# A change to a kernel

A Trainium2 kernel in Tile. Each change is traced through the code before it is run; then its result is given, and at the end why.

## The inputs

From the reference program:

~~~python
D_MODEL = 1024
BATCH = 1
SEQ = 128
DEPTH = 2
DEC_BATCH = 1
DEC_SEQ = 512
PAST_LEN = 128
GRID_W = 64
EPS = 1e-6
H_Q = 8
H_KV = 2
HEAD_DIM = 128
ATTN_W = H_Q * HEAD_DIM
KV_W = H_KV * HEAD_DIM
ROPE_THETA = 10000.0
Q_BLOCK = 128
D_INNER = 2 * D_MODEL
SSM_HEAD_DIM = 64
SSM_HEADS = D_INNER // SSM_HEAD_DIM
SSM_GROUPS = 4
SSM_STATE = 128
SSM_CONV = 3
SSM_CHUNK = 128
CONV_CH = D_INNER + 2 * SSM_GROUPS * SSM_STATE
D_FF = 2816
FFN_CONV = 3
IN_SIZES = (ATTN_W, KV_W, KV_W, D_INNER, CONV_CH, 2 * SSM_HEADS, D_MODEL, D_MODEL)
IN_W = ATTN_W + 2 * KV_W + D_INNER + CONV_CH + 2 * SSM_HEADS + 2 * D_MODEL
kernel_name = 'hybrid_dit_gqa_ssd_convffn_step'
_drawn_inputs = setup_inputs
def setup_inputs(seed: int = 0) -> dict:
    key = jax.random.key(seed)
    ks = jax.random.split(key, 26)
    f32 = jnp.float32
    def nrm(k, shape, s):
        return jax.random.normal(k, shape, f32) * s
    dt0 = jnp.exp(jax.random.uniform(ks[14], (DEPTH, 2, SSM_HEADS), f32, math.log(1e-3), math.log(1e-1)))
    return {
        'x_prompt': nrm(ks[0], (BATCH, SEQ, D_MODEL), 1.0),
        'x_sample': nrm(ks[1], (DEC_BATCH, DEC_SEQ, D_MODEL), 1.0),
        'c': nrm(ks[2], (DEC_BATCH, D_MODEL), 1.0),
        'cache_k': nrm(ks[3], (DEC_BATCH, DEPTH, PAST_LEN, H_KV, HEAD_DIM), 1.0),
        'cache_v': nrm(ks[4], (DEC_BATCH, DEPTH, PAST_LEN, H_KV, HEAD_DIM), 1.0),
        'state_ssd': nrm(ks[5], (DEC_BATCH, DEPTH, 2, SSM_HEADS, SSM_HEAD_DIM, SSM_STATE), 0.5),
        'c_ctx': nrm(ks[6], (D_MODEL,), 1.0),
        'w_mod': nrm(ks[7], (DEPTH, D_MODEL, 6 * D_MODEL), D_MODEL ** -0.5),
        'b_mod': nrm(ks[8], (DEPTH, 6 * D_MODEL), 0.01),
        'w_in': nrm(ks[9], (DEPTH, D_MODEL, IN_W), D_MODEL ** -0.5),
        'q_norm': 1.0 + nrm(ks[10], (DEPTH, HEAD_DIM), 0.02),
        'k_norm': 1.0 + nrm(ks[11], (DEPTH, HEAD_DIM), 0.02),
        'conv_w': nrm(ks[12], (DEPTH, SSM_CONV, CONV_CH), SSM_CONV ** -0.5),
        'conv_b': nrm(ks[13], (DEPTH, CONV_CH), 0.01),
        'dt_bias': dt0 + jnp.log(-jnp.expm1(-dt0)),
        'a_log': jnp.log(jax.random.uniform(ks[15], (DEPTH, 2, SSM_HEADS), f32, 1.0, 16.0)),
        'd_skip': 1.0 + nrm(ks[16], (DEPTH, SSM_HEADS), 0.02),
        'ssd_norm': 1.0 + nrm(ks[17], (DEPTH, D_INNER), 0.02),
        'w_attn_o': nrm(ks[18], (DEPTH, ATTN_W, D_MODEL), ATTN_W ** -0.5),
        'w_ssd_o': nrm(ks[19], (DEPTH, D_INNER, D_MODEL), D_INNER ** -0.5),
        'w_out': nrm(ks[20], (DEPTH, D_MODEL, D_MODEL), D_MODEL ** -0.5),
        'w_up': nrm(ks[21], (DEPTH, D_MODEL, 2 * D_FF), D_MODEL ** -0.5),
        'ffn_conv_w': nrm(ks[22], (DEPTH, FFN_CONV, 2 * D_FF), FFN_CONV ** -0.5),
        'ffn_conv_b': nrm(ks[23], (DEPTH, 2 * D_FF), 0.01),
        'w_down': nrm(ks[24], (DEPTH, D_FF, D_MODEL), D_FF ** -0.5),
    }
def setup_inputs(seed=0):
    import zlib
    import numpy as np
    out = dict(_drawn_inputs(seed))
    spreads = {}
    factors = {'cache_k': 4.022,
     'cache_v': 3.617,
     'q_norm': 8.0,
     'k_norm': 2.805,
     'conv_b': 4.295,
     'd_skip': 8.0,
     'ssd_norm': 5.975,
     'ffn_conv_b': 6.792}
    for name, (base, spread) in spreads.items():
        noise = np.random.default_rng([zlib.crc32(name.encode()), seed]).standard_normal(out[name].shape)
        drawn = base * np.exp(spread * noise) if base else spread * noise
        out[name] = __import__('jax').numpy.asarray(drawn.astype(out[name].dtype))
    for name, factor in factors.items():
        out[name] = (out[name] * factor).astype(out[name].dtype)
    return out
~~~

## The kernel

This version passes the check below. Parts that the changes do not touch are left out, as marked.

~~~python
import numpy as np
import concourse.bass as bass
import concourse.tile as tile
from concourse import mybir
from concourse._compat import with_exitstack
F32 = mybir.dt.float32
F32R = mybir.dt.float32r
BF16 = mybir.dt.bfloat16
U8 = mybir.dt.uint8
AF = mybir.ActivationFunctionType
ALU = mybir.AluOpType
AX = mybir.AxisListType
PSUM = bass.MemoryType.PSUM
DRAM = bass.MemoryType.DRAM
DEPTH = 2
P = 128
NT = 5
TOK = 640
# ... lines 19 to 30 stand in the diff
SCALE = 128.0 ** -0.5
NFF = 22
C_Q, C_K, C_Z, C_X, C_B, C_C, C_DT, C_GA, C_GS = 0, 1024, 1536, 3584, 5632, 6144, 6656, 6720, 7744
def col(c):
    return 0 if c == 0 else 130 + (c - 1) * P
def _mask(dims, cache={}):
    m = cache.get(dims)
# ... lines 38 to 51 left out
class _Tile:
    def __init__(self, tag, bufs):
        self.tag, self.bufs = tag, bufs
# ... lines 55 to 65 left out
class Flow:
# ... lines 67 to 81 left out
    def tile(self, pool, shape, dt, tag, name, bufs=1, dram=False):
        t = pool.tile(list(shape), dt, tag=tag, name=name, bufs=bufs)
        rec = _Tile(None if dram else tag, bufs)
        self.tiles[t.tensor.name] = rec
        return t
    def _region(self, ap):
# ... lines 88 to 91 left out
        if t.tag is None:
            return t, 0, 1, ap.offset, ap.offset + sum(s * (n - 1) for s, n in dims) + 1
        ps, pn = dims[0]
        p0, f0 = divmod(ap.offset, ps)
        m = _mask(tuple(dims[1:])) << f0
        if ap.space == PSUM:
            m = sum(1 << b for b in range(ps // 512) if m >> (512 * b) & ((1 << 512) - 1))
# ... lines 99 to 113 left out
    def record(self, lane, fn, call, args, kw):
# ... lines 115 to 132 left out
        for a in outs:
# ... lines 134 to 138 left out
            for lst in (t.writes, t.reads):
                keep = []
# ... lines 141 to 196 left out
    def issue(self):
# ... lines 198 to 218 left out
        def offer(i):
            lane, _, _, _, touched, _ = ops[i]
# ... lines 221 to 238 left out
        while done < n:
# ... lines 240 to 253 left out
            while coming[e] and coming[e][0][0] <= tb:
                _, i = heapq.heappop(coming[e])
                heapq.heappush(avail[e], (self.RANK[e][ops[i][5]], i))
            _, i = heapq.heappop(avail[e])
            _, _, cost, _, touched, _ = ops[i]
# ... lines 259 to 274 left out
            else:
                if e == "pe":
                    while tb >= (tick + 1) * self.TICK:
# ... lines 278 to 309 left out
def hybrid_step_kernel(
    ctx, tc, x_prompt, x_sample, cond_lat, cache_k, cache_v, state_ssd, cond_ctx, w_mod, b_mod, w_in,
    q_norm, k_norm, conv_w, conv_b, dt_bias, a_log, d_skip, ssd_norm, w_attn_o, w_ssd_o, w_out, w_up,
    ffn_conv_w, ffn_conv_b, w_down, consts, y_p, y_s, new_k, new_v, new_s,
):
    nc = tc.nc
    flow = Flow(nc)
    act, dve, pe, pool, dma = flow.act, flow.dve, flow.pe, flow.pool, flow.dma
    kp = ctx.enter_context(tc.tile_pool(name="kp", bufs=1))
    wp = ctx.enter_context(tc.tile_pool(name="wp", bufs=3))
    slabs = ctx.enter_context(tc.tile_pool(name="slabs", bufs=1))
    tmp = ctx.enter_context(tc.tile_pool(name="tmp", bufs=1))
    smp = ctx.enter_context(tc.tile_pool(name="smp", bufs=4))
    pf = ctx.enter_context(tc.tile_pool(name="pf", bufs=3, space=PSUM))
    pp = ctx.enter_context(tc.tile_pool(name="pp", bufs=1, space=PSUM))
    p1 = ctx.enter_context(tc.tile_pool(name="p1", bufs=2, space=PSUM))
    pq = ctx.enter_context(tc.tile_pool(name="pq", bufs=1, space=PSUM))
    dr = ctx.enter_context(tc.tile_pool(name="dr", bufs=1, space=DRAM))
    uid = [0]
# ... lines 329 to 336 stand in the diff
        c = "f" if flow.cls == "f" else "d"
        return flow.tile(tmp, shape, dt, "tmp" + c, nm("tmp"), NTMP[c])
    def t2(shape=(P, 512), dt=F32):
        return cv(shape, dt)
    def sm(n, tag=None, bufs=4, dt=F32):
        tag = tag or f"sm{n}{flow.cls}"
        return flow.tile(smp, [P, n], dt, tag, nm("sm"), bufs)
    def keep(shape, dt, tag):
        return flow.tile(kp, shape, dt, tag, nm(tag), 1)
    def ps2():
        return flow.tile(pp, [P, 2, 512], F32, "pp", nm("pp"), 1)
    def ps1():
        if flow.cls == "f":
            return flow.tile(pq, [P, 512], F32, "pq", nm("pq"), 1)
        return flow.tile(p1, [P, 512], F32, "p1", nm("p1"), 2)
    def psf():
        return flow.tile(pf, [P, 512], F32, "pf", nm("pf"), 3)
    def scratch(name, shape, dt=F32):
        return flow.tile(dr, shape, dt, name, name, 1, dram=True)
    def mm(out, lhsT, rhs, start, stop):
        pe.matmul(out, lhsT=lhsT, rhs=rhs, start=start, stop=stop)
    def bc(ap, shape):
        return ap.to_broadcast(list(shape))
    cst = keep([P, 3 * P], F32, "cst")
    ident, trif, trib = cst[:, 0:P], cst[:, P:2 * P], cst[:, 2 * P:3 * P]
    mask = keep([P, P], U8, "mask")
    ones = keep([P, P], F32, "ones")
    dve.memset(ones, 1.0)
    neghalf = keep([P, 8], F32, "neghalf")
    dve.memset(neghalf, -0.5)
    pick = keep([P, 2, 2], F32R, "pick")
    def emit_consts():
# ... lines 369 to 373 left out
        for k in range(2):
            act.copy(pick[:, k, k:k + 1], ones[:, 0:1])
    cT = keep([P, 2, 8], F32, "cT")
    def emit_cond():
# ... lines 378 to 385 left out
        act.activation(ctan, pc[:, 0:16], AF.Tanh, scale=0.5)
        dve.tensor_scalar(craw, pc[:, 0:16], 0.5, None, ALU.mult)
        dve.scalar_tensor_tensor(cT.rearrange("p a b -> p (a b)"), ctan, 1.0, craw, ALU.add, ALU.mult)
    modrow, attn_s, x_s, bm_s, row_s, sz_s, tg_s, ga_s, pb_s, y_sc = [], [], [], [], [], [], [], [], [], []
    for l in range(DEPTH):
        modrow.append(scratch(f"modrow{l}", [2, 6144]))
        attn_s.append(scratch(f"attn{l}", [2, NT, P, 512]))
        x_s.append(scratch(f"xs{l}", [4, NT, P, 512]))
        bm_s.append(scratch(f"bm{l}", [4, P, 3, PADW]))
        row_s.append(scratch(f"row{l}", [4, NT, 2, 8, P]))
        sz_s.append(scratch(f"sz{l}", [4, NT, P, 512]))
        tg_s.append(scratch(f"tg{l}", [4, NT, P, 512]))
        ga_s.append(scratch(f"ga{l}", [2, NT, P, 512]))
        pb_s.append(scratch(f"pb{l}", [2, NT, P, 512]))
        y_sc.append(scratch(f"y{l}", [4, NT, P, 512]))
    xres = scratch("xres", [NT, 2, P, 512])
    def wraw(parts, wide):
        r = slabd([P, 2048]) if wide else flow.tile(wp, [P, 2048], F32, "wr", nm("wr"), 2)
        o = 0
        for ap in parts:
            a, b = ap.shape[1], ap.shape[2]
# ... lines 407 to 409 left out
    def wprep(parts, wide=False):
        if callable(parts):
            return parts()
        parts, scales = parts if isinstance(parts, tuple) else (parts, None)
        r, n = wraw(parts, wide) if wide != 2 else (None, 2048)
        hi = flow.tile(wp, [P, 2048], F32R, "wh", nm("wh"), 3)
        lo = flow.tile(wp, [P, 2048], F32R, "wl", nm("wl"), 3)
        if wide == 2:
            for j in range(4):
                o = slice(j * 512, j * 512 + 512)
# ... lines 420 to 423 left out
                act.copy(hi[:, o], t)
                dve.tensor_sub(lo[:, o], t, hi[:, o].bitcast(F32))
        elif scales is None:
            act.copy(hi[:, 0:n], r[:, 0:n])
            dve.tensor_sub(lo[:, 0:n], r[:, 0:n], hi[:, 0:n].bitcast(F32))
        else:
            for j, w in enumerate(scales()):
                o = slice(j * 512, j * 512 + 512)
                act.mul(hi[:, o], r[:, o], w)
                dve.scalar_tensor_tensor(lo[:, o], r[:, o], w, hi[:, o].bitcast(F32), ALU.mult, ALU.subtract)
        return hi, lo
    def w_feat(w, l, c0, n=256, k0=0, kn=8):
        return [w[l, k0 * P:(k0 + kn) * P, c0:c0 + n].rearrange("(k p) f -> p k f", p=P)]
    def w_tok(w, l, c0, k0, kn=4):
        return [w[l, k0 * P:(k0 + kn) * P, c0:c0 + 512].rearrange("(k p) f -> p k f", p=P)]
    def split(hi, lo, src):
        act.copy(hi, src)
        dve.tensor_sub(lo, src, hi.bitcast(F32))
    def tok_major(units, xT, ks):
        ps = psf()
        n = len(ks)
        for a, kt in enumerate(ks):
            uh, ul = units[a // 4]
            wh = uh[:, (a % 4) * 512:(a % 4) * 512 + 512]
            wl = ul[:, (a % 4) * 512:(a % 4) * 512 + 512]
            xh, xl = xT(0, kt), xT(1, kt)
            mm(ps, xh, wh, a == 0, False)
            mm(ps, xl, wh, False, False)
            mm(ps, xh, wl, False, a == n - 1)
# ... lines 453 to 472 stand in the diff
                    split(pieces[4 * i + 2 * r], pieces[4 * i + 2 * r + 1], t)
                tiles.append(lambda a, kt, i=i: pieces[4 * i + 2 * (kt // 4) + a][:, kt % 4, :])
        return tiles, load
    def feat_half(unit, cw, o, xT, n):
        ps = psf()[:, 0:n]
        uh, ul = unit
        for kt in range(8):
            wh = uh[:, kt * cw + o:kt * cw + o + P]
            wl = ul[:, kt * cw + o:kt * cw + o + P]
            xh, xl = xT(0, kt), xT(1, kt)
            mm(ps, wh, xh, kt == 0, False)
            mm(ps, wh, xl, False, False)
# ... lines 485 to 501 stand in the diff
        def raw(self, k):
            j, b = int(k[0]) - 1, int(k[1]) - 1
            return self.R[j][:, :, b * TH:b * TH + TH]
        def part(self, k, src=None):
            x = self.X[k]
            if k == "12":
                for i in range(2):
                    split(x[0][i], x[1][i], self.raw(k)[:, 2 * i:2 * i + 2])
# ... lines 510 to 528 stand in the diff
                return x[a][kt // 2][:, kt % 2, :] if isinstance(x, list) else x[:, a, kt % 4, :]
            return of
    class Sums:
        def __init__(self, parts):
            r, _ = wraw(parts, False)
            v = r.rearrange("p (j k i c) -> p j k i c", j=2, k=4, i=2)
            hl = [[flow.tile(wp, [P, 4, 4, P], F32R, n, nm(n), 3) for n in ("wh", "wl")] for _ in range(2)]
            def put(t, o, n, src):
                h, l = hl[t][0][:, o:o + n], hl[t][1][:, o:o + n]
                src = src if n > 1 else src.unsqueeze(1)
                split(h, l, src)
# ... lines 540 to 556 left out
    def product(ps, w, x, start):
        wh, wl = w
        for k in range(4):
            for j, (w, b) in enumerate(((wh, 0), (wh, 1), (wl, 0))):
# ... lines 561 to 564 left out
    def halves(raw):
        return (slice(0, P), raw[:, 1:P + 1]), (slice(P, TH), raw[:, P + 3:TH + 3])
    behind = []
    def catch_up():
        while behind:
            behind.pop(0)()
    def win_unit(W, X, bufs, taps, done):
        W, X = W.w, X.X
        a, c = psf()[:, 0:TH], psf()[:, 0:TH]
        flow.cls = "d"
        ta, tb = cv((P, 2, TH)), cv((P, 2, TH))
        b = flow.tile(p1, [P, 512], F32, "p1", nm("p1"), 2)[:, 0:TH]
        flow.cls = "f"
# ... lines 578 to 582 left out
        def conv(k, raw, cc):
            w0, w1, w2, bias = taps(k)
            act.activation(cc, raw[:, 1:COLS + 1], AF.Identity, scale=w1, bias=bias)
            conv_taps(raw, cc, w0, w2)
            done(k)
        product(a, W["a11"], X["11"], True)
        now(act.copy, p1c, a)
        product(c, W["s1"], X["t1"], True)
        now(act.copy, p5c, c)
        catch_up()
        product(a, W["s2"], X["t2"], False)
        now(act.copy, u2, a)
        product(b, W["a12"], X["21"], True)
        r0, c0 = bufs(0)
        for src, dst in halves(r0):
            now(dve.tensor_add, dst, p1c[:, src], b[:, src])
        product(c, W["s4"], X["22"], False)
        now(dve.tensor_add, r0[:, TH + 3:COLS + 1], u2, c)
        product(a, W["s3"], X["t3"], False)
        now(act.copy, u3, a)
        conv(0, r0, c0)
        def rest():
            product(a, W["a22"], X["t4"], False)
            r1, c1 = bufs(1)
            dve.scalar_tensor_tensor(r1[:, TH + 3:COLS + 1], u3, -1.0, p5c, ALU.mult, ALU.subtract)
# ... lines 608 to 610 left out
        behind.append(rest)
    def rstd_of(ss, n, scale, eps=EPS):
        pool.tensor_scalar(ss, ss, scale, eps, ALU.mult, ALU.add)
        pool.tensor_tensor(ss, ss, neghalf[:, 0:n], op=ALU.pow)
    def norm_x(xh, xns, junk):
# ... lines 616 to 621 left out
        for n in range(2):
            dve.tensor_scalar(xns[n], xh[n], ss, None, ALU.mult)
    def norm_T(xn, ps=None):
        ps = flow.tile(p1, [P, 512], F32, "p1", nm("p1"), 2) if ps is None else ps
        for k in range(4):
            pe.transpose(ps[:, k * P:(k + 1) * P], xn[:, k * P:(k + 1) * P], ident)
        return ps.rearrange("p (k t) -> p k t", k=4)
    def norm_mod(src, h, i, n, modT, hT, on_act):
        cnd = 1 if i == 0 else 0
        for k in range(4):
            sc = modT[:, cnd, 8 + 4 * n + k:9 + 4 * n + k]
            sh = modT[:, cnd, 4 * n + k:4 * n + k + 1]
            if on_act:
# ... lines 635 to 651 stand in the diff
        dma.dma_start(modrow[l][:, m * 512:(m + 1) * 512], br[0:2, :])
    def mw():
        return t2() if flow.cls == "m" else flow.tile(tmp, [P, 512], F32, "mw", nm("mw"), 1)
    def mod_bias(l, m):
        br = mw()
        dma.dma_start(br[0:2, :], bc(b_mod[l:l + 1, m * 512:(m + 1) * 512], [2, 512]))
        return br
    def mod_gen(l, m):
        acc = [flow.tile(tmp, [P, 512], F32, "macc", nm("macc"), 2) for _ in range(2)]
        for kt in range(8):
            w = mw()
            dma.dma_start(w, w_mod[l, kt * P:(kt + 1) * P, m * 512:(m + 1) * 512])
            for cnd in range(2):
                s = cT[:, cnd, kt:kt + 1]
                if kt == 0:
                    dve.tensor_scalar(acc[cnd], w, s, None, ALU.mult)
                else:
                    dve.scalar_tensor_tensor(acc[cnd], w, s, acc[cnd], ALU.mult, ALU.add)
            yield
        ps = ps1()
        for cnd in range(2):
            hi, lo = t2(dt=F32R), t2(dt=F32R)
            split(hi, lo, acc[cnd])
# ... lines 675 to 679 left out
    def beside(n=1):
        for _ in range(n):
            while side and next(side[0], 0) == 0:
                side.pop(0)
    def mod_T_first(ws):
        t = sm(32, "modT", 2).rearrange("p (a b) -> p a b", a=2)
        cs = sm(32, "modT", 2, F32R).rearrange("p (k r a) -> p k r a", k=8, r=2)
        split(cs[:, :, 0, :], cs[:, :, 1, :], cT.rearrange("p a k -> p k a"))
        for n in range(2):
            for m in range(2):
                us = ws[4 * n + 2 * m:4 * n + 2 * m + 2]
                ps = psf()
                for kt in range(8):
                    for r in range(2):
                        w = us[kt // 4][r][:, (kt % 4) * 512:(kt % 4) * 512 + 512]
                        mm(ps[0:4, :], cs[:, kt].rearrange("p r a -> p (r a)"), w, kt + r == 0, kt + r == 8)
                flow.cls = "d"
                rows = t2() if n else flow.tile(tmp, [P, 512], F32, "macc", nm("macc"), 2)
# ... lines 698 to 700 left out
                act.copy(rows[0:4, :], ps[0:4, :])
                pt = flow.tile(p1, [P, 512], F32, "p1", nm("p1"), 2)
# ... lines 703 to 705 left out
                dve.tensor_reduce(tv, pt[:, 0:24].rearrange("p (k r a) -> p a k r", k=4, r=3), AX.X, ALU.add)
# ... lines 707 to 709 left out
    def mod_T(l, which):
# ... lines 711 to 716 left out
        ps = ps1()
        pe.transpose(ps[:, 0:32], r[0:32, :], ident[0:32, 0:32])
        t = sm(32, "modT", 2).rearrange("p (a b) -> p a b", a=2)
        act.copy(t.rearrange("p a b -> p (a b)"), ps[:, 0:32])
        dve.tensor_scalar(t[:, :, 8:16], t[:, :, 8:16], 1.0, None, ALU.add)
        return t
    def gate_bc(l, which, n):
        res = []
        for cnd in range(2):
            g = t2()
            o = which * 3072 + 2048 + n * 512
            dma.dma_start(g, bc(modrow[l][cnd:cnd + 1, o:o + 512], [P, 512]))
            res.append(g)
        return res
# ... lines 731 to 744 stand in the diff
    def silu2(raw, cc):
        raw = raw[:, 0:COLS]
        act.activation(raw, cc, AF.Tanh)
        dve.scalar_tensor_tensor(cc, raw, 1.0, cc, ALU.add, ALU.mult)
    pending = []
    def later(fn):
        old = list(pending)
# ... lines 752 to 760 left out
    def add(specs, fn):
        items.append((specs, fn))
    def small_tables(l, S):
# ... lines 764 to 767 left out
        ps = ps1()
        pe.transpose(ps[:, 0:112], r[0:112, :], ident[0:112, 0:112])
        S["nw"] = keep([P, 16], F32, "nw")
        act.copy(S["nw"], ps[:, 96:112])
        S["cw"] = keep([P, 4, 24], F32, "cw")
# ... lines 773 to 779 left out
        ps = ps1()
        pe.transpose(ps[:, 0:88], ra[0:88, :], ident[0:88, 0:88])
        pe.transpose(ps[:, 88:176], rb[0:88, :], ident[0:88, 0:88])
        S["fw"] = keep([P, 4, 2, NFF], F32, "fw")
        v = ps[:, 0:176].rearrange("p (i a j) -> p i a j", i=4, a=2)
        act.copy(S["fw"].rearrange("p i a j -> p (i a j)"), ps[:, 0:176])
        S["dtb"] = keep([64, 1], F32, "dtb")
        dma.dma_start(S["dtb"], dt_bias[l].rearrange("d (h o) -> (d h) o", o=1))
        S["ea"] = keep([P, 64], F32, "ea")
        dma.dma_start(S["ea"], bc(a_log[l].rearrange("d h -> (d h)").unsqueeze(0), [P, 64]))
        act.activation(S["ea"], S["ea"], AF.Exp)
        S["dsk"] = keep([P, 32], F32, "dsk")
        dma.dma_start(S["dsk"], bc(d_skip[l:l + 1, :], [P, 32]))
    def rope_tables(l, S):
        rp = slabd([P, 20, P])
        S["rope"] = rp
        qs, kn = rp[:, 16, :], rp[:, 17, :]
        dma.dma_start(qs, bc(q_norm[l:l + 1, :], [P, P]))
        dma.dma_start(kn, bc(k_norm[l:l + 1, :], [P, P]))
        dve.tensor_scalar(qs, qs, SCALE, None, ALU.mult)
# ... lines 800 to 802 left out
        for a, w in ((0, qs), (1, kn)):
            dve.tensor_mul(rp[:, 8 * a:8 * a + 4, :], cs, bc(w.unsqueeze(1), [P, 4, P]))
# ... lines 805 to 811 left out
    Ss = [{} for _ in range(DEPTH)]
    def layer(l):
        S = Ss[l]
# ... lines 815 to 871 left out
                ps = tok_major(ws, tile_h(S["hT"], i), range(8))
# ... lines 873 to 882 left out
        def q_item(g):
            def fn(ws):
# ... lines 885 to 890 left out
                for i in range(NT):
                    ps = tok_major(ws, tile_h(S["hT"], i), range(8))
                    q = qk_normed(ps, 0, 4, i, 0)
                    pt = transpose_to(q, 4)
                    if i == 0:
                        act.copy(qc, pt)
                    else:
                        o = slice((i - 1) * P, i * P)
                        split(qT[0][:, :, o], qT[1][:, :, o], pt)
            return fn
        def attn_out(o, g, i):
            t = t2()
            act.copy(t, o)
            dma.dma_start(attn_s[l][g, i], t)
        def attn_gen(g):
# ... lines 906 to 912 left out
            dve.tensor_reduce(mx, sv, AX.X, ALU.max, negate=True)
            pr = t2((P, 4, P))
            for h in range(4):
                act.activation(pr[:, h, :], sv[:, h, :], AF.Exp, bias=mx[:, h:h + 1], accum_out=sums[:, h:h + 1])
            dve.reciprocal(sums, sums)
            dve.scalar_tensor_tensor(pr, pr, 0.5, bc(sums.unsqueeze(2), [P, 4, P]), ALU.mult, ALU.mult)
            pT = t2()
            act.copy(pT, transpose_to(pr, 4).rearrange("p h d -> p (h d)"))
# ... lines 921 to 924 left out
            for t in range(4):
                q0 = t * P
                pr = []
                for h in range(4):
                    pr.append(cv((P, TOK)))
# ... lines 930 to 938 left out
                    act.activation(
                        pr[h].rearrange("p (a b) -> p a b", a=2), s[:, :, 0:HT], AF.Exp,
                        bias=mx, accum_out=sums,
                    )
                    dve.reciprocal(sums, sums)
                    dve.tensor_scalar(pr[h], pr[h], sums, 0.5, ALU.mult, ALU.mult)
                    beside()
                o = ps1()
                for kt in range(NT):
                    pt = ps1()
                    for h in range(4):
                        pe.transpose(pt[:, h * P:(h + 1) * P], pr[h][:, kt * P:(kt + 1) * P], ident)
                    ph, pl = t2(dt=F32R), t2(dt=F32R)
                    split(ph, pl, pt)
                    vh = V[:, kt, g * P:(g + 1) * P]
                    vl = V[:, 5 + kt, g * P:(g + 1) * P]
                    mm(o, vh, ph, kt == 0, False)
                    mm(o, vh, pl, False, False)
                    mm(o, vl, ph, False, kt == NT - 1)
                    if kt % 2 == 0:
                        beside()
                attn_out(o, g, t + 1)
                yield
        def dt_item(ws):
# ... lines 963 to 971 stand in the diff
                pe.transpose(pt[:, c * 64:(c + 1) * 64], raw[0:64, col(c):col(c) + P], ident[0:64, 0:64])
# ... lines 973 to 982 stand in the diff
            act.copy(x, pt[:, 0:n])
            u = arr()
            act.activation(u, pt[:, 0:n], AF.Abs)
            act.activation(u, u, AF.Exp, scale=-1.0)
            s = arr()
            dve.tensor_scalar(s, u, 2.0, None, ALU.add)
# ... lines 989 to 992 left out
            dve.tensor_scalar(w, u, 1.0 / 19, None, ALU.mult)
            for d in (17, 15, 13, 11, 9, 7, 5, 3):
                dve.scalar_tensor_tensor(w, w, 1.0 / d, u, ALU.add, ALU.mult)
            dve.scalar_tensor_tensor(w, w, 1.0, s, ALU.add, ALU.mult)
            dve.tensor_scalar(w, w, 2.0, None, ALU.mult)
# ... lines 998 to 1003 left out
            dve.scalar_tensor_tensor(da, dt, -1.0, bc(S["ea"].unsqueeze(1), [P, NT, 64]), ALU.mult, ALU.mult)
            pc = ps1()
            pcv = pc[:, 0:n].rearrange("p (c d h) -> p c d h", c=NT, d=2)
            for d, tr in ((0, trif), (1, trib)):
                mm(pc[:, d * 160:(d + 1) * 160], tr, da[:, :, 32 * d:32 * d + 32], True, True)
# ... lines 1009 to 1011 left out
            for d in range(2):
                act.copy(cum[:, :, d, :], pc[:, d * 160:(d + 1) * 160].rearrange("p (c h) -> p c h", c=NT))
# ... lines 1014 to 1023 left out
            for c in range(NT):
                pr = ps1()
                mm(pr[0:64, 0:256], da[:, c, :], cst[:, P:3 * P], True, True)
                act.copy(rb[0:32, c, :], pr[0:32, 0:P])
                act.copy(rb[32:64, c, :], pr[32:64, P:2 * P])
# ... lines 1029 to 1033 left out
        def to_tok(cc, dst):
            for c0, n in ((0, 3), (3, 2)):
                pt = ps1()
                for c in range(n):
                    pe.transpose(pt[:, c * P:(c + 1) * P], cc[:, col(c0 + c):col(c0 + c) + P], ident)
                act.copy(dst[:, c0:c0 + n, :], pt[:, 0:n * P].rearrange("p (c f) -> p c f", c=n))
        def xbc_conv(unit, cw_, o, j):
            w = S["cw"]
            raw, cc = conv_bufs()
            for h in range(2):
                ps = feat_half(unit, cw_, o, part_h(S["hT"], h), HALF[h])
                conv_in(raw, cc, ps, h, w[:, 1, j:j + 1], w[:, 3, j:j + 1])
            conv_taps(raw, cc, w[:, 0, j:j + 1], w[:, 2, j:j + 1])
            silu2(raw, cc)
            return cc
        def x_item(g, u):
            def fn(ws):
                for a in range(2):
                    jj = 2 * u + a
                    cc = xbc_conv(ws[0], 256, a * P, 4 * g + jj)
                    def out(cc=cc, jj=jj):
                        st = cv((P, NT, P))
                        to_tok(cc, st)
# ... lines 1057 to 1059 left out
        def bc_item(g):
            def fn(ws):
                cc = xbc_conv(ws[0], P, 0, 16 + g)
                dma.dma_start(bm_s[l][g, :, 0, 0:COLS], cc)
                def out(cc=cc):
                    st = cv((P, NT, P))
                    to_tok(cc, st)
                    dma.dma_start(bm_s[l][g, :, 2, 0:TOK], st.rearrange("p c f -> p (c f)"))
                later(out)
                cc = xbc_conv((ws[0][0][:, 1024:2048], ws[0][1][:, 1024:2048]), P, 0, 20 + g)
                dma.dma_start(bm_s[l][g, :, 1, 0:COLS], cc)
                flush()
            return fn
        def z_item(g):
            def fn(ws):
                for i in range(NT):
                    ps = tok_major(ws, tile_h(S["hT"], i), range(8))
                    tz = t2()
                    act.activation(tz, ps, AF.Tanh, scale=0.5)
                    dve.scalar_tensor_tensor(tz, tz, 1.0, ps, ALU.add, ALU.mult)
                    dma.dma_start(sz_s[l][g, i], tz)
            return fn
        def gate_item(u):
            def fn(ws):
                for i in range(NT):
                    ps = tok_major(ws, tile_h(S["hT"], i), range(8))
                    tg = t2()
                    act.activation(tg, ps, AF.Tanh, scale=0.5)
# ... lines 1088 to 1093 left out
        def ssd_gen(g):
            hs = slice(8 * g, 8 * g + 8)
            def hd(t, c, d):
                return t[:, c, 32 * d + 8 * g:32 * d + 8 * g + 8]
            if g == 0:
                S["ssq"] = keep([P, NT, 4], F32, "ssq")
            def x_chunk(c):
# ... lines 1101 to 1107 stand in the diff
            Bf, Cf, Bt = raw[:, 0, :], raw[:, 1, :], raw[:, 2, 0:TOK].rearrange("p (c n) -> p c n", c=NT)
            pa, pb = ps1(), ps1()
            for c in range(NT):
                o = col(c)
                dst = pb[:, 0:P] if c == 0 else pa[:, (c - 1) * P:c * P]
                mm(dst, Bf[:, o:o + P], Cf[:, o:o + P], True, True)
            s = slice(0, COLS)
            act.copy(bm[:, 0, s], Cf[:, s])
            dve.tensor_sub(bm[:, 1, s], Cf[:, s], Bf[:, s])
            cb = cv((P, NT, P))
            act.copy(cb[:, 0, :], pb[:, 0:P])
            act.copy(cb[:, 1:5, :], pa.rearrange("p (c f) -> p c f", c=4))
            dg = cv((P, NT, P))
            cbd = sm(5)
            dve.tensor_mul(dg, cb, bc(ident.unsqueeze(1), [P, NT, P]))
            dve.tensor_reduce(cbd, dg, AX.X, ALU.add)
            e2 = sm(40, "e2", 2).rearrange("p (a b) -> p a b", a=NT)
            dve.tensor_mul(e2, S["dt"][:, :, 32 + 8 * g:40 + 8 * g], bc(cbd.unsqueeze(2), [P, NT, 8]))
            dve.tensor_add(e2, e2, bc(S["dsk"][:, hs].unsqueeze(1), [P, NT, 8]))
# ... lines 1127 to 1129 left out
            def xdd(x, c, d):
                t = t2((P, 8, 64))
                dve.tensor_mul(t, heads(x), bc(hd(S["dd"], c, d).unsqueeze(2), [P, 8, 64]))
                return t.rearrange("p h q -> p (h q)")
            x = x_chunk(0)
            for d in range(2):
# ... lines 1136 to 1140 left out
                act.copy(st, ps.rearrange("p (q n) -> p q n", q=4))
                dma.dma_start(new_s[0, l, d, hs].rearrange("(q t) p n -> (t p) q n", t=2), st)
            yield
            hb = slabd([P, 5, 512])
            def init(d, dst):
                t = t2((P, 4, P))
                dma.dma_start(t, state_ssd[0, l, d, hs].rearrange("(q t) p n -> (t p) q n", t=2))
                act.copy(dst, transpose_to(t, 4).rearrange("p h d -> p (h d)"))
            def advance(x, c, d, old, new):
# ... lines 1150 to 1152 left out
                dve.tensor_mul(
                    new.rearrange("p (h q) -> p h q", h=8), old.rearrange("p (h q) -> p h q", h=8),
                    bc(hd(S["et"], c, d).unsqueeze(2), [P, 8, 64]),
                )
                dve.tensor_add(new, new, ps)
# ... lines 1158 to 1163 left out
            def tail(c, y):
                pt = transpose_to(y.rearrange("p (k f) -> p k f", k=4), 4)
                t = t2((P, 4, P))
                act.copy(t, pt)
                dma.dma_start(y_sc[l][g, c], t.rearrange("p k t -> p (k t)"))
            put_off = None
            for c in range(NT):
                x = x_chunk(c)
                R = slabd([P, 2, 8, P])
# ... lines 1173 to 1235 left out
        def ssd_oA_item(n):
            def fn(ws):
                for i in range(NT):
                    ps = tok_major(ws, S["yA"][i], range(8))
                    t = t2()
                    act.copy(t, ps)
# ... lines 1242 to 1247 left out
        def ssd_oB_item(n):
            def fn(ws):
                if n == 0:
                    rs = sm(NT, "rs", 1)
                    S["rs"] = rs
                    dve.tensor_reduce(rs, S["ssq"], AX.X, ALU.add)
                    rstd_of(rs, NT, 1.0 / (4 * 2048))
                    dve.tensor_scalar(rs, rs, 0.25, None, ALU.mult)
                    S["mT"] = [[slabd([P, 4, TOK], F32R) for _ in range(2)] for _ in range(2)]
                mT = S["mT"]
                for i in range(NT):
# ... lines 1259 to 1262 left out
                    ps = tok_major(ws, S["yB"][i], range(8))
                    dve.tensor_add(pb, ps, pb)
                    dve.scalar_tensor_tensor(pb, tg, 1.0, pb, ALU.add, ALU.mult)
                    dve.scalar_tensor_tensor(ga, pb, S["rs"][:, i:i + 1], ga, ALU.mult, ALU.add)
                    def out(ga=ga, i=i):
                        pt = transpose_to(ga.rearrange("p (k t) -> p k t", k=4), 4)
                        o = slice(i * P, (i + 1) * P)
                        split(mT[0][n][:, :, o], mT[1][n][:, :, o], pt)
# ... lines 1271 to 1273 left out
        def x_update(i, n, ps, g, first, out=None):
# ... lines 1275 to 1280 left out
        def w_out_item(n):
            def fn(ws):
# ... lines 1283 to 1285 left out
                if n == 1:
                    S["h2"] = Blocks() if l in WIN else new_hT()
                for i in range(NT):
                    ps = tok_major(ws, tile_of(S["mT"], i * P), range(8))
                    x, t = x_update(i, n, ps, g, l == 0)
                    if n == 1:
                        norm_tile(x_load(i, 0, False), x, t, i, S["modT2"], S["h2"])
                        if l in WIN and i == 2:
                            S["h2"].part("11")
                            S["h2"].part("21")
                if l in WIN and n == 1:
                    S["h2"].part("12")
                    S["h2"].part("22")
# ... lines 1299 to 1310 stand in the diff
                    j = j0 + a
                    if h == 0:
                        bufs[a, s] = conv_bufs()
                    raw, cc = bufs[a, s]
                    if l in WIN:
                        ps = feat_half(ws[s], 256, a * P, S["h2"].cols(h), TH)
                        if h == 0:
                            for src, dst in halves(raw):
                                act.copy(dst, ps[:, src])
                        else:
                            act.copy(raw[:, TH + 3:COLS + 1], ps)
                            act.activation(
                                cc, raw[:, 1:COLS + 1], AF.Identity, scale=f[:, 1, s, j:j + 1], bias=f[:, 3, s, j:j + 1]
                            )
                    else:
                        ps = feat_half(ws[s], 256, a * P, part_h(S["h2"], h), HALF[h])
                        conv_in(raw, cc, ps, h, f[:, 1, s, j:j + 1], f[:, 3, s, j:j + 1])
                    if h == 1:
                        conv_taps(raw, cc, f[:, 0, s, j:j + 1], f[:, 2, s, j:j + 1])
                        gated(a, s)
                def gated(a, s):
                    if s == 1:
                        k = jl + a
# ... lines 1334 to 1340 stand in the diff
                if any(isinstance(w, Sums) for w in ws):
                    for s in range(2):
                        if isinstance(ws[s], Sums):
                            win_unit(
                                ws[s], S["h2"], lambda a, s=s: new(a, s),
                                lambda a, s=s: [f[:, r, s, j0 + a:j0 + a + 1] for r in range(4)],
                                lambda a, s=s: gated(a, s),
                            )
                        else:
# ... lines 1350 to 1352 left out
                                    catch_up()
                    return
                if p == 0 and jl == 0:
                    seq = [(a, s, h) for h in range(2) for a in range(2) for s in range(2)]
                else:
                    seq = [(a, s, h) for a in range(2) for s in range(2) for h in range(2)]
                for a, s, h in seq:
# ... lines 1360 to 1367 stand in the diff
                if last and n == 1 and l + 1 < DEPTH:
# ... lines 1369 to 1375 stand in the diff
                        out = y_p[0, :, s] if i == 0 else y_s[0, (i - 1) * P:i * P, s]
                    x, t = x_update(i, n, ps, g, False, out)
                    if last and n == 1 and l + 1 < DEPTH:
                        norm_tile(x_load(i, 0, False), x, t, i, state["modT1"], state["hT"])
            return fn
        def run_gen(key, make, n):
            def fn(_):
# ... lines 1383 to 1385 left out
                for _i in range(n):
                    next(S[key], None)
                flow.cls = "f"
            return fn
        def begin(ws):
            S["last"] = len(flow.ops) - 2
            S["hT"] = new_hT()
            xh = [x_load(0, n, True) for n in range(2)]
            norm_x(xh, xh, t2())
            for n, S["m1"] in enumerate(mod_T_first(ws)):
                norm_mod(norm_T(xh[n], ps1()), xh[n].rearrange("p (k t) -> p k t", k=4), 0, n, S["m1"], S["hT"], n == 0)
        begin.early = True
        def start(_):
            if l == 0:
                flow.hold = S["last"]
                for i in range(1, NT):
                    norm_tile(x_load(i, 0, True), x_load(i, 1, True), t2(), i, S["m1"], S["hT"])
                    if i == 1:
                        rope_tables(l, S)
                side.extend(mod_gen(0, m) for m in range(4, 10))
            else:
                S["hT"] = state["hT"]
        def mod_item(lw, m):
            def fn(_):
                flow.cls = "m"
                for _ in mod_gen(lw, m):
# ... lines 1412 to 1414 left out
        def mods_next(m):
            if l + 1 < DEPTH and m < 12:
                mod_item(l + 1, m)
        if l == 0:
            add([w_tok(w_mod, 0, 1024 * m + 512 * n, 4 * u) for n in range(2) for m in range(2) for u in range(2)], begin)
        add([], start)
        two = lambda w, c0: [w_tok(w, l, c0, 0), w_tok(w, l, c0, 4)]
        add(two(w_in, C_K), kv_item)
        if l == 0:
            add([], lambda _: (emit_consts(), small_tables(l, S)))
# ... lines 1425 to 1448 left out
        def w_norm(n, k0):
            return w_tok(w_ssd_o, l, 512 * n, k0), lambda: [S["nw"][:, k0 + j:k0 + j + 1] for j in range(4)]
        oa = [([w_norm(n, 0), w_norm(n, 4)], ssd_oA_item(n)) for n in range(2)]
        order = z + gt + ao + oa
        if l == 0:
            add([], lambda _: beside(100))
        ns = 4 * 8
        done = 0
        for k, it in enumerate(order):
# ... lines 1458 to 1461 left out
            while done < tgt:
                g = done // 8
                add([], run_gen(("ssd", g), lambda g=g: ssd_gen(g), 1))
                done += 1
        for n in range(2):
            add([w_norm(n, 8), w_norm(n, 12)], ssd_oB_item(n))
        for n in range(2):
            add(two2(l, n), w_out_item(n))
        mi = 0
# ... lines 1471 to 1492 stand in the diff
                    mi += 1
    def two2(l, n):
        return [w_tok(w_out, l, 512 * n, 0), w_tok(w_out, l, 512 * n, 4)]
    for l in range(DEPTH):
        layer(l)
    AHEAD = 2
    specs = [s for sp, _ in items for s in sp]
# ... lines 1500 to 1503 left out
    for sp, fn in items:
        want = min(len(specs), used + len(sp) + (0 if hasattr(fn, "early") else AHEAD))
        while nxt < want and nxt < used + max(3, len(sp)):
            ready.append(wprep(specs[nxt], (1, 1, 1, 1, 1, 0, 0, 2)[nxt] if nxt < 8 else 0))
            nxt += 1
        ws = ready[used:used + len(sp)]
        used += len(sp)
        fn(ws)
    with tc.manual_schedule():
        flow.issue()
_INS = [
    'x_prompt', 'x_sample', 'c', 'cache_k', 'cache_v', 'state_ssd', 'c_ctx', 'w_mod', 'b_mod', 'w_in', 'q_norm',
    'k_norm', 'conv_w', 'conv_b', 'dt_bias', 'a_log', 'd_skip', 'ssd_norm', 'w_attn_o', 'w_ssd_o', 'w_out', 'w_up',
    'ffn_conv_w', 'ffn_conv_b', 'w_down',
# ... lines 1518 to 1527 left out
    after = (i[:, None] > i[None, :]).astype(np.float32)
# ... lines 1529 to 1541 left out
def kernel(**inputs):
# ... lines 1543 to 1547 left out
    for name, a in ins:
        a = np.ascontiguousarray(a)
        arrays[f"in_{name}_dram"] = a
        args.append(nc.dram_tensor(f"in_{name}_dram", a.shape, mybir.dt.from_np(a.dtype), kind="ExternalInput").ap())
    for i, (shape, dtype) in enumerate(_OUTS):
        dt = mybir.dt.from_np(np.dtype(dtype))
        args.append(nc.dram_tensor(f"out_{i}_dram", shape, dt, kind="ExternalOutput").ap())
# ... lines 1555 to 1558 left out
~~~

## The check

Each version is built for the chip and then run in the instruction-level simulator with its race detector on. The run must end, and the outputs must be finite and agree with the reference within bounds. A version can fail by a data race, a semaphore race, a deadlock, NaN or inf, wrong values, a read of memory that it has not written, or a refusal by the build. The simulator fills memory that was never written with NaN and refuses most reads of bytes that still belong to an earlier tile. Tile gives a tile its slot at its first write; tiles of one tag take their slots in the order in which the code first writes them, while other ready work may be reordered; a deadlock over slots is found when the kernel is built.

## Change 1, to the kernel above

~~~diff
--- before.py
+++ after.py
@@ -19,12 +19,14 @@
 HT = 320
 COLS = 642
 PADW = 644
-HALF = (256, 384)
+HALF = (386, 256)
+HOFF = (0, 386)
 DM = 1024
 EPS = 1e-6
-NSLABD = 7
+NSLABD = 6
 WIN = (1,)
 WINS = (0,)
+CH = [(6, 6, 6, 4) if l in WIN else (8, 8, 6) for l in range(DEPTH)]
 TH = 320
 NACT = 4
 NTMP = {"f": 7, "d": 7}
@@ -329,8 +331,8 @@
     def nm(s):
         uid[0] += 1
         return f"{s}_{uid[0]}"
-    def slab(shape, dt=F32):
-        return flow.tile(slabs, shape, dt, "slab", nm("slab"), 4)
+    def slab(h, shape, dt=F32):
+        return flow.tile(slabs, shape, dt, f"slab{h}", nm("slab"), 2)
     def slabd(shape, dt=F32):
         return flow.tile(slabs, shape, dt, "slabd", nm("slab"), NSLABD)
     def cv(shape=(P, PADW), dt=F32):
@@ -453,20 +455,21 @@
         return ps
     def tile_of(qT, c0):
         return lambda a, kt: qT[a][kt // 4][:, kt % 4, c0:c0 + P]
+    def part(i):
+        return (0, col(i)) if i < 3 else (1, col(i) - HOFF[1])
     def tile_h(hT, i):
-        return lambda a, kt: hT[a][kt // 4][:, kt % 4, i * P:(i + 1) * P]
-    def padded(t, b, o=0):
-        if b == 0:
-            return t[:, o:o + 2 * P + 4].rearrange("p (a t) -> p a t", a=2)[:, :, 0:P]
-        return t[:, o + col(2):o + COLS].rearrange("p (a t) -> p a t", a=3)
+        h, o = part(i)
+        return lambda a, kt: hT[a][h][:, kt, o:o + P]
     def tok_load(src, q0):
         pieces = []
         tiles = []
         def load(n):
             for _ in range(n):
                 i = len(tiles)
-                t = (slab if i < 4 else slabd)([P, 4, 4, P], F32R)
-                pieces.extend(t[:, j] for j in range(4))
+                while len(pieces) < 4 * i + 4:
+                    h, k = (0, 6) if len(pieces) < 12 else (1, 4)
+                    t = slab(h, [P, k, 4, P], F32R)
+                    pieces.extend(t[:, j] for j in range(k))
                 for r in range(2):
                     t = t2((P, 4, P))
                     dma.dma_start(t.rearrange("p k t -> p (k t)"), src[q0 + r, i])
@@ -485,17 +488,18 @@
             mm(ps, wl, xh, False, kt == 7)
         return ps
     def part_h(hT, b):
-        o = slice(0, HALF[0]) if b == 0 else slice(HALF[0], TOK)
-        return lambda a, kt: hT[a][kt // 4][:, kt % 4, o]
+        return lambda a, kt: hT[a][b][:, kt, :]
     def new_hT():
         res = []
         for _ in range(2):
-            res.append([slab([P, 4, TOK], F32R) for _ in range(2)])
+            pair = [slab(h, [P, 8, HALF[h]], F32R) for h in range(2)]
+            pool.memset(pair[0][:, :, P:P + 2].bitcast(F32), 0.0)
+            res.append(pair)
         return res
     class Blocks:
         def __init__(self):
             self.R = [slabd([P, 4, TOK]) for _ in range(2)]
-            self.X = {k: slab([P, 2, 4, TH], F32R) for k in ("11", "21", "22")}
+            self.X = {k: slab(h, [P, 2, 4, TH], F32R) for k, h in (("11", 0), ("21", 0), ("22", 1))}
             flow.cls = "d"
             self.X["12"] = [[t2((P, 2, TH), F32R) for _ in range(2)] for _ in range(2)]
             flow.cls = "f"
@@ -510,19 +514,18 @@
                 return
             split(x[:, 0], x[:, 1], self.raw(k) if src is None else src)
         def sums(self):
-            tr = slabd([P, 2, 4, TH])
             for k in ("t1", "t2", "t3"):
                 self.X[k] = slabd([P, 2, 4, TH], F32R)
-            self.X["t4"] = slab([P, 2, 4, TH], F32R)
-            dve.tensor_sub(tr[:, 0], self.raw("11"), self.raw("12"))
-            self.part("t1", tr[:, 0])
-            dve.scalar_tensor_tensor(tr[:, 1], tr[:, 0], -1.0, self.raw("22"), ALU.mult, ALU.subtract)
-            self.part("t2", tr[:, 1])
-            t3, t4 = self.raw("12"), self.raw("21")
-            dve.tensor_sub(t3, self.raw("22"), t3)
-            self.part("t3", t3)
-            dve.scalar_tensor_tensor(t4, tr[:, 1], -1.0, t4, ALU.mult, ALU.subtract)
-            self.part("t4", t4)
+            self.X["t4"] = slab(1, [P, 2, 4, TH], F32R)
+            b11, b12, b21, b22 = (self.raw(k) for k in ("11", "12", "21", "22"))
+            dve.tensor_sub(b11, b11, b12)
+            self.part("t1", b11)
+            dve.tensor_sub(b12, b22, b12)
+            self.part("t3", b12)
+            dve.scalar_tensor_tensor(b22, b11, -1.0, b22, ALU.mult, ALU.subtract)
+            self.part("t2", b22)
+            dve.scalar_tensor_tensor(b21, b22, -1.0, b21, ALU.mult, ALU.subtract)
+            self.part("t4", b21)
         def cols(self, b):
             def of(a, kt):
                 x = self.X[f"{kt // 4 + 1}{b + 1}"]
@@ -635,17 +638,18 @@
                 act.activation(h[:, k, :], src[:, k, :], AF.Identity, scale=sc, bias=sh)
             else:
                 dve.tensor_scalar(h[:, k, :], src[:, k, :], sc, sh, ALU.mult, ALU.add)
-        if not isinstance(hT, Blocks):
-            o = slice(i * P, (i + 1) * P)
-            split(hT[0][n][:, :, o], hT[1][n][:, :, o], h)
+        if isinstance(hT, Blocks):
+            return
+        b, o = part(i)
+        ks = slice(4 * n, 4 * n + 4)
+        split(hT[0][b][:, ks, o:o + P], hT[1][b][:, ks, o:o + P], h)
     def norm_tile(x0, x1, t, i, modT, hT):
         xns = [x0, t]
         norm_x([x0, x1], xns, t)
         for n in range(2):
+            h = xns[n].rearrange("p (k t) -> p k t", k=4)
             if isinstance(hT, Blocks):
                 h = hT.R[n][:, :, i * P:(i + 1) * P]
-            else:
-                h = xns[n].rearrange("p (k t) -> p k t", k=4)
             norm_mod(norm_T(xns[n]), h, i, n, modT, hT, n == 0)
     def mod_rows(l, m, ps, br):
         dve.tensor_add(br[0:2, :], ps[0:2, :], br[0:2, :])
@@ -731,14 +735,12 @@
     def conv_bufs():
         raw, cc = cv()[:, 0:COLS + 2], cv()[:, 0:COLS]
         pool.memset(raw[:, 0:1], 0.0)
-        pool.memset(raw[:, P + 1:P + 3], 0.0)
-        pool.memset(cc[:, P:P + 2], 0.0)
         pool.memset(raw[:, COLS + 1:COLS + 2], 0.0)
         return raw, cc
     def conv_in(raw, cc, ps, h, w1, b):
-        ps = ps.rearrange("p (a t) -> p a t", t=P)
-        act.activation(padded(cc, h), ps, AF.Identity, scale=w1, bias=b)
-        act.copy(padded(raw, h, 1), ps)
+        o = HOFF[h]
+        act.activation(cc[:, o:o + HALF[h]], ps, AF.Identity, scale=w1, bias=b)
+        act.copy(raw[:, 1 + o:1 + o + HALF[h]], ps)
     def conv_taps(raw, cc, w0, w2):
         dve.scalar_tensor_tensor(cc, raw[:, 0:COLS], w0, cc, ALU.mult, ALU.add)
         dve.scalar_tensor_tensor(cc, raw[:, 2:2 + COLS], w2, cc, ALU.mult, ALU.add)
@@ -963,9 +965,7 @@
             raw = cv()
             for h in range(2):
                 ps = feat_half(ws[0], P, 0, part_h(S["hT"], h), HALF[h])
-                act.activation(
-                    padded(raw[0:64], h), ps[0:64].rearrange("p (a t) -> p a t", t=P), AF.Identity, bias=S["dtb"]
-                )
+                act.activation(raw[0:64, HOFF[h]:HOFF[h] + HALF[h]], ps[0:64, :], AF.Identity, bias=S["dtb"])
             flow.cls = "d"
             pt = ps1()
             for c in range(NT):
@@ -973,10 +973,8 @@
             n = NT * 64
             def arr():
                 return t2()[:, 0:n]
-            kar = slabd([P, 5, NT, 64])
-            kn = iter(range(5))
             def karr(tag):
-                return kar[:, next(kn)]
+                return keep([P, NT, 64], F32, tag)
             def fl(t):
                 return t.rearrange("p a b -> p (a b)")
             x = arr()
@@ -1101,7 +1099,7 @@
                 t = t2()
                 dma.dma_start(t, x_s[l][g, c])
                 return t
-            bm = slabd([P, 4, COLS], F32R)
+            bm = slabd([P, 4, PADW], F32R)
             raw = bm.bitcast(F32)
             dma.dma_start(raw[:, 0:2, 0:COLS], bm_s[l][g, :, 0:2, 0:COLS])
             dma.dma_start(raw[:, 2, 0:TOK], bm_s[l][g, :, 2, 0:TOK])
@@ -1299,12 +1297,19 @@
                     S["h2"].sums()
             return fn
         def up_item(p, jl):
-            j0 = 8 * p + jl
+            j0 = sum(CH[l][:p]) + jl
             def fn(ws):
                 if jl == 0:
-                    nq = 2 if 8 * p + 4 < NFF else 1
-                    S["g", p] = [[slabd([P, 4, COLS], F32R) for _ in range(nq)] for _ in range(2)]
-                gs = S["g", p]
+                    if l in WIN:
+                        S["g", p] = [slabd([P, 2, 2, COLS], F32R) for _ in range(CH[l][p] // 2)]
+                    else:
+                        nq = 2 if CH[l][p] > 4 else 1
+                        S["g", p] = [[slabd([P, 4, PADW], F32R) for _ in range(nq)] for _ in range(2)]
+                gp = S["g", p]
+                def gs(a, k):
+                    if l in WIN:
+                        return gp[k // 2][:, a, k % 2:k % 2 + 1]
+                    return gp[a][k // 4][:, k % 4:k % 4 + 1]
                 f = S["fw"]
                 bufs = {}
                 def half(a, s, h):
@@ -1334,7 +1339,7 @@
                         (raw, cc), cu = bufs[a, 1], bufs[a, 0][1]
                         act.activation(raw[:, 0:COLS], cc, AF.Silu)
                         dve.tensor_mul(cc, raw[:, 0:COLS], cu)
-                        split(gs[0][k // 4][:, k % 4, :], gs[1][k // 4][:, k % 4, :], cc)
+                        split(gs(0, k)[:, :, 0:COLS], gs(1, k)[:, :, 0:COLS], cc.unsqueeze(1))
                 def new(a, s):
                     bufs[a, s] = conv_bufs()
                     return bufs[a, s]
@@ -1360,8 +1365,13 @@
                     half(a, s, h)
             return fn
         def down_item(p, n):
-            ks = range(min(8, NFF - 8 * p))
-            last = 8 * p + 8 >= NFF
+            ks = range(CH[l][p])
+            last = p == len(CH[l]) - 1
+            def g_of(i):
+                gp = S["g", p]
+                if l in WIN:
+                    return lambda a, kt: gp[kt // 2][:, a, kt % 2, col(i):col(i) + P]
+                return tile_of(gp, col(i))
             def fn(ws):
                 catch_up()
                 g = gate_bc(l, 1, n)
@@ -1369,7 +1379,7 @@
                     state["modT1"] = mod_T(l + 1, 0)
                     state["hT"] = new_hT()
                 for i in range(NT):
-                    ps = tok_major(ws, tile_of(S["g", p], col(i)), ks)
+                    ps = tok_major(ws, g_of(i), ks)
                     out = None
                     if last and l + 1 == DEPTH:
                         s = slice(n * 512, n * 512 + 512)
@@ -1471,22 +1481,22 @@
         if l == 0:
             mod_item(0, 10)
             mod_item(0, 11)
-        for p in range(3):
-            nk = min(8, NFF - 8 * p)
+        for p, nk in enumerate(CH[l]):
+            k0 = sum(CH[l][:p])
             for jl in range(0, nk, 2):
-                j = 8 * p + jl
+                j = k0 + jl
                 us = [w_feat(w_up, l, P * j, 256), w_feat(w_up, l, P * (NFF + j), 256)]
                 if l in WIN and p + jl > 0:
                     us = [(lambda u=u: Sums(u)) if s in WINS else u for s, u in enumerate(us)]
                 add(us, up_item(p, jl))
                 mods_next(mi)
                 mi += 1
-            if p == 2:
+            if p == len(CH[l]) - 1:
                 mods_next(mi)
                 if l + 1 < DEPTH:
                     add([], lambda _: (small_tables(l + 1, Ss[l + 1]), rope_tables(l + 1, Ss[l + 1])))
             for n in range(2):
-                specs = [w_tok(w_down, l, 512 * n, 8 * p + k, min(4, nk - k)) for k in range(0, nk, 4)]
+                specs = [w_tok(w_down, l, 512 * n, k0 + k, min(4, nk - k)) for k in range(0, nk, 4)]
                 add(specs, down_item(p, n))
                 if p < 2:
                     mods_next(mi)
~~~

### Trace

1. The hunks in order.
- Constants: `HALF` becomes (386, 256), with `HOFF` (0, 386); `NSLABD` goes 7 to 6; `CH` gives (8,8,6) for layer 0 and (6,6,6,4) for layer 1.
- `slab`: tag "slab" with 4 slots becomes "slab0" and "slab1" with 2 each.
- `tile_h`, `part`: hT is indexed by column half; `padded` goes. `tok_load` packs 6, 6, 4, 4 pieces.
- `part_h`, `new_hT`: halves are [P,8,386] and [P,8,256], with a Pool memset of columns 128:130 of half 0.
- `Blocks`: X tiles move to the new tags; `sums` works in place in R and drops `tr`.
- `norm_mod`: writes through `part(i)` unless hT is a `Blocks`; `norm_tile`: only the choice of `h` is reordered.
- `conv_bufs`: loses the memsets of `raw[:, P + 1:P + 3]` and `cc[:, P:P + 2]`. `conv_in` writes contiguous ranges.
- `dt_item`: contiguous write; `karr` becomes `keep`.
- `bm`: width 644. `up_item`, `down_item` and the layer loop: chunks by `CH`, with a new gate tile shape.

2. Column geometry. `col` gives 0, 130, 258, 386, 514. `part(2)` is (0, 258), ending at 386, the width of half 0. `part(3)` is (1, 0) and `part(4)` is (1, 128), ending at 256. 386 + 256 = 642 = COLS. Columns 128 and 129 of half 0 are written by the memset, for both the hi and lo tiles. The matmul output is 386 fp32, 1544 bytes, inside a 2 KiB bank, the limit in the Trainium skill's PSUM page. Everything `part_h` reads has a writer.

3. `conv_in` in layer 0. The matmul over zero columns gives zeros in ps[128:130]. `act.copy(raw[:, 1 + o:1 + o + HALF[h]], ps)` then writes raw[1:387] and raw[387:643], so raw[129:131] is zero without the old memset. cc[0:386] and cc[386:642] are written whole; the pads hold bias, are finite, and no `col(...)` slice reads them. For callers that pass through `conv_in`, the removed memsets are replaced.

4. `dt_item`: raw[0:64] is written over 0:642, and the transposes read `col(c):col(c) + P`. Closed. The five `karr` tiles move to kp; their tags are in omitted lines, so distinctness cannot be read.

5. `tok_load`. i=0: list 0, a slab0 tile of 6 pieces. i=1: 6 < 8, a second slab0 tile, 12 pieces. i=2: 12 suffices. i=3: slab1, 16. i=4: slab1, 20. Two of each tag, equal to its slots. Tile 1 straddles both slab0 tiles, so a following load of tile 0 must wait for the old tile 1's reader as well. Could that lock up? The reader is a matmul with three "pf" slots, and `issue` picks from heaps of ready work, so a waiting split does not stop PE. No cycle appears in the printed lines.

6. slabd at 6 slots. `mT` takes 4 and `Blocks.R` 2, which is 6. After `mT` is read, t1, t2, t3 join R for 5. Chunk 0 in layer 1 takes 3 tiles of [P,2,2,642] with t1 to t3, making 6, once R is dead; R's last read is in `sums`. Chunk p+1 is first written after `down_item(p)` in code order. Layer 0 uses 4 plus one rope tile. Closed for the printed lines; attention's allocations are omitted.

7. Space. slab was 4 × 10240 = 40960 and is now 2 × 12352 + 2 × 10240 = 45184. slabd was 7 × 10272 = 71904 and is now 6 × 10304 = 61824. kp gains up to 5 × 1280 = 6400. The net is +544 bytes; the full total cannot be formed.

8. `sums` algebra. b11 becomes 11−12. t3 = 22−12 is formed before b22 is overwritten. b22 becomes −(b11) − 22, the old `tr[:, 1]`. b21 becomes −b22 − 21, the old t4. `part("12")` and `part("22")` read R earlier in the code. Equal to before.

9. Gate tiles. `gs(0, k)[:, :, 0:COLS]` is [P,1,642], matched by `cc.unsqueeze(1)`. `g_of` reads gp[kt // 2][:, a, kt % 2] for kt 0 to 5, all written by k 0 to 5. In layer 1 the chunk bases are 0, 6, 12, 18, and the chunk sizes sum to 22. For nk=6 the down weights are 4 + 2 k-tiles. Closed.

10. Who else calls `conv_bufs`, and does each caller write raw[129:131]? In layer 1, `half` does not use `conv_in`. With h == 0 it runs `for src, dst in halves(raw): act.copy(dst, ps[:, src])`. `halves` is unchanged: `raw[:, 1:P + 1]` is raw[1:129], and `raw[:, P + 3:TH + 3]` is raw[131:323]. With h == 1, `raw[:, TH + 3:COLS + 1]` is raw[323:643]. The new `conv_bufs` writes only raw[0:1] and raw[643:644]. Columns 129 and 130 have no writer.

11. Is that gap read? Straight after, `act.activation(cc, raw[:, 1:COLS + 1], AF.Identity, ...)` reads raw[1:643], both columns included. `conv_taps` reads raw[0:642] and raw[2:644], also over them; token 127 takes raw[129] as its right neighbour and token 128 takes raw[130] as its left one. Blocks.X holds 640 packed columns with no zero pad, so the zeros of `new_hT` cannot reach here.

12. Does an omitted line fill the gap? `half` is printed from `j = j0 + a` to `gated(a, s)`, and `conv_bufs` is printed whole. The omitted lines of `win_unit` cannot serve the first layer-1 item: p + jl = 0 gives plain units, so `half` alone runs, over all four (a, s). `win_unit` has the same gap in its printed writes, through `halves(r0)`, and its `conv` also reads `raw[:, 1:COLS + 1]`.

13. What is in those bytes? `raw` is a fresh `cv()` tile in a rotating scratch tag, used all through layer 0, so the slot's columns 129 and 130 carry an earlier tile's bytes. The read happens on every schedule, because no write of those bytes exists to be ordered.

14. Remaining point: `pool.memset` through `.bitcast(F32)` on an F32R tile in SBUF. The Trainium skill lists memset among GPSIMD's operations, and the bytes are in SBUF. Whether the builder objects to F32R bytes written as F32 is not shown.

15. Weighing. Layer 0 traces cleanly because its matmul now supplies the zero pad. Layer 1's Winograd-style path still depended on the removed `pool.memset(raw[:, P + 1:P + 3], 0.0)`. Its first up item reads two columns never written in that tile, a certain fault on every schedule. Omitted slabd users and the F32R memset are only possible faults. The forecast is a refused read of unwritten or stale bytes at the layer-1 activation over raw[1:643].

Verdict before the run: it reads memory that it has not written, or goes out of bounds (chance of passing: 4 in 100).

### Result

The version read memory that it had not written, or went out of bounds.

~~~text
RuntimeError: Attempt to read data for sbuf tensor tmp_3614_3718 (id: 2607) accessed memory that's potentially conflicting with
  - tmp_3583_3687 (line 85, id: 2581)
~~~

## Trying a fix

Steps 10 to 13 found this fault: the message's tmp_3614_3718 is likely the layer-1 `raw`, and tmp_3583_3687 the earlier holder of its slot. The repair must zero raw[129:131]. `conv_bufs` serves both `half` and `win_unit`; `cc` is written whole.

~~~diff
--- before.py
+++ after.py
@@ -736,4 +736,5 @@
         raw, cc = cv()[:, 0:COLS + 2], cv()[:, 0:COLS]
         pool.memset(raw[:, 0:1], 0.0)
+        pool.memset(raw[:, P + 1:P + 3], 0.0)
         pool.memset(raw[:, COLS + 1:COLS + 2], 0.0)
         return raw, cc
~~~

Every `raw` then has columns 129 and 130 zeroed before the layer-1 activation and both taps read them. In layer 0 `conv_in` writes zeros over the same columns, so the values stay and the dependency is tracked. No tile or byte is added. What remains is whatever the first fault hid. Chance of passing: 85 in 100.

The patched version passed the check.

The run confirms that zeroing `raw[:, P + 1:P + 3]` in `conv_bufs` cures the fault under the check; the patched version was not run on a chip. The forecast's "Every `raw`" is too wide: `dt_item` takes its own from `cv()`. The patch gives up one dropped memset in layer 0 too, where `conv_in` already writes these zeros and its copy must now follow the memset. A memset in `half` and `new` when `l in WIN` would spare layer 0.

## Why change 1 failed

The deciding rule comes from the check: most reads of bytes that still belong to an earlier tile are refused, this activation's among them. Before the change, the unconditional `pool.memset(raw[:, P + 1:P + 3], 0.0)` in `conv_bufs` protected the same reads, whichever caller filled the rest of `raw`. By the code a chip would be harmed too: tokens 127 and 128 would take stale scratch as convolution neighbours where zero is meant (not run).

The trace in hindsight. Steps 10 to 12 decided it and hold. Step 13's stale slot agrees with the failing run. Step 7's recount holds: +4224 − 10080 + 6400 = +544 bytes. Steps 4, 5 and 6 left the `karr` tags, the issue order and attention's slabd use to omitted lines; the patched version keeps all three and passes, so they are no fault under this check. Step 14's doubt is also settled for the builder: the program was built and reached a run with that memset in place. The same gap in `win_unit` was not reached separately by any run shown; it calls the same helper through `new`, so the restored line covers it.

To carry over. When a shared helper's zero fill is removed because a new producer supplies the zeros, list every caller of the helper and check that, before any read of the cleared columns, each one writes into them the values that the read needs.
